# A change to a kernel

A Trainium2 kernel in raw Bass. Each change is traced through the code before it is run; then its result is given, and at the end why.

## The inputs

From the reference program:

~~~python
D_MODEL = 1024
BATCH = 1
SEQ = 1024
DEPTH = 1
CHUNK = 64
D_MIX = D_MODEL
POOL_WIDTH = D_MIX // 2
POOL_WINDOWS = (2, 4, 8, 16)
POOL_GROUPS = len(POOL_WINDOWS)
POOL_CH = POOL_WIDTH // POOL_GROUPS
HEAD_DIM = 64
N_Q_HEADS = (D_MIX - POOL_WIDTH) // HEAD_DIM
N_KV_HEADS = 2
Q_PER_KV = N_Q_HEADS // N_KV_HEADS
WINDOW = 128
N_WIN_CHUNKS = WINDOW // CHUNK
D_FF = 4 * D_MODEL
Q_WIDTH = N_Q_HEADS * HEAD_DIM
KV_WIDTH = N_KV_HEADS * HEAD_DIM
IN_WIDTH = POOL_WIDTH + Q_WIDTH + 2 * KV_WIDTH
NORM_EPS = 1e-6
MASK_VALUE = -1e30
kernel_name = "hybrid_pool_swa_sink_alibi_trunk"
_drawn_inputs = setup_inputs
def setup_inputs(seed: int = 0) -> dict:
    key = jax.random.key(seed)
    ks = jax.random.split(key, 12)
    f32 = jnp.float32
    x = jax.random.normal(ks[0], (BATCH, SEQ, D_MODEL), f32)
    norm1_g = 1.0 + 0.05 * jax.random.normal(ks[1], (DEPTH, D_MODEL), f32)
    w_in = jax.random.normal(ks[2], (DEPTH, D_MODEL, IN_WIDTH), f32) * D_MODEL ** -0.5
    pool_w = jax.random.normal(ks[3], (DEPTH, POOL_GROUPS, POOL_CH, POOL_CH), f32) * POOL_CH ** -0.5
    pool_scale = 1.0 + 0.1 * jax.random.normal(ks[4], (DEPTH, POOL_WIDTH), f32)
    q_norm_g = 1.0 + 0.05 * jax.random.normal(ks[5], (DEPTH, HEAD_DIM), f32)
    k_norm_g = 1.0 + 0.05 * jax.random.normal(ks[6], (DEPTH, HEAD_DIM), f32)
    sinks = 0.5 * jax.random.normal(ks[7], (DEPTH, N_Q_HEADS), f32)
    w_out = jax.random.normal(ks[8], (DEPTH, D_MIX, D_MODEL), f32) * D_MIX ** -0.5
    norm2_g = 1.0 + 0.05 * jax.random.normal(ks[9], (DEPTH, D_MODEL), f32)
    w_up = jax.random.normal(ks[10], (DEPTH, D_MODEL, D_FF), f32) * D_MODEL ** -0.5
    w_down = jax.random.normal(ks[11], (DEPTH, D_FF, D_MODEL), f32) * D_FF ** -0.5
    return {"x": x, "norm1_g": norm1_g, "w_in": w_in, "pool_w": pool_w,
            "pool_scale": pool_scale, "q_norm_g": q_norm_g, "k_norm_g": k_norm_g,
            "sinks": sinks, "w_out": w_out, "norm2_g": norm2_g,
            "w_up": w_up, "w_down": w_down}
def setup_inputs(seed=0):
    import zlib
    import numpy as np
    out = dict(_drawn_inputs(seed))
    spreads = {}
    factors = {'q_norm_g': 7.525, 'k_norm_g': 7.373, 'sinks': 8.0}
    for name, (base, spread) in spreads.items():
        noise = np.random.default_rng([zlib.crc32(name.encode()), seed]).standard_normal(out[name].shape)
        drawn = base * np.exp(spread * noise) if base else spread * noise
        out[name] = __import__('jax').numpy.asarray(drawn.astype(out[name].dtype))
    for name, factor in factors.items():
        out[name] = (out[name] * factor).astype(out[name].dtype)
    return out
~~~

## The kernel

This version passes the check below. Parts that the changes do not touch are left out, as marked.

~~~python
import concourse.bass as bass
from concourse import mybir
from contextlib import ExitStack
F32 = mybir.dt.float32
F32R = mybir.dt.float32r
BF16 = mybir.dt.bfloat16
ALU = mybir.AluOpType
ACT = mybir.ActivationFunctionType
AX = mybir.AxisListType
P = 128
BANK = 512
HI, LO = 0, 1
def hybrid_trunk(nc, x, x_T, columns, w_in, pool_w, w_out, norm2_g, w_up, w_down, out):
    SEQ, D = x.shape[1], x.shape[2]
    IN_W = w_in.shape[2]
    GROUPS = pool_w.shape[1]
    POOL_W = GROUPS * P
    HD = 64
    NQ = (IN_W - POOL_W - 2 * P) // HD
    D_FF = w_up.shape[2]
    CHUNK = HD
    Q_W = NQ * HD
    KT = D // P
    NT = SEQ // P
    NCH = 2 * NT
    PAIRS = NQ // 2
    WINDOWS = [2 << g for g in range(GROUPS)]
    HALO = WINDOWS[-1]
    EPS = 1e-6
    MASK = -1e30
    NF = D_FF // P
    NCK = NF // 2
    HALF = SEQ // 2
    KH = KT // 2
    ORDER = [h * KH + m for m in range(KH) for h in range(2)]
# ... lines 36 to 42 left out
    x1_keep = nc.dram_tensor("x1_keep", [NT, P, D], F32, kind="Internal").ap()
    h_keep = nc.dram_tensor("h_keep", [7, NCK, P, HALF], F32, kind="Internal").ap()
    with ExitStack() as ctx:
        def sem(name):
            return ctx.enter_context(nc.semaphore(name))
        base = nc.sbuf_base + -nc.sbuf_base % 64
        def place(name, kb, shape, dtype):
            t = nc.alloc_sbuf_tensor_at(name, shape, dtype, offset=base + kb * 1024)
            return t[tuple(slice(None) for _ in shape)]
        X_AT = {(0, 1): 0, (0, 0): 16, (1, 0): 32, (1, 1): 48}
        xs = {q: place(f"xs{q[0]}{q[1]}", kb, [P, 2, KH, HALF], F32R) for q, kb in X_AT.items()}
        def act(part, kh, t, parts=slice(0, P)):
            return xs[kh, t // KH][parts, part, :, (t % KH) * P:(t % KH + 1) * P]
        def act_f(part, kh, t, parts=slice(0, P)):
            return act(part, kh, t, parts).bitcast(F32)
        WGT = 2 * KT * IN_W
# ... lines 59 to 61 left out
        FREE = 16320
        mem = place("mem", 144, [P, FREE], F32)
        at = [0]
        def take(words):
            a = at[0]
            at[0] += words
            assert at[0] <= FREE
            return a
        def view(a, words):
            return mem[:, a:a + words]
        KV_W = 2 * P
        UB = HALO + P
# ... lines 74 to 103 left out
        W_OUT_SLOT = [0, 1, 2, 3, 4, 0, 1, 4]
# ... lines 105 to 115 left out
        NH = NQ + 2
# ... lines 117 to 120 left out
        pair = lambda: [small(PAIRS) for _ in range(2)]
        smax, neg_max, sink_gap, sink_exp, row_sum, denom, inv_den = (pair() for _ in range(7))
        t_op = {m: place(f"t_{m}", kb, [P, 2, KH, HALF], F32R) for m, kb in (("M6", 64), ("M4", 80), ("M5", 96))}
        t_pair = place("t_pair", 144, [P, KH, 4, KH, P], F32)
        ring = [place(f"ring{i}", kb, [P, 2, KH, P], F32R) for i, kb in enumerate((128, 132, 112, 116, 120, 124))]
        raw = [place(f"raw{i}", kb, [P, KT, 2 * P], F32) for i, kb in enumerate((176, 136))]
        w_diff = [place(f"w_diff{i}", 184 + 2 * i, [P, KH, P], F32) for i in range(2)]
        u_one, u_seven, u_two = ([place(f"{n}{i}", kb + 2 * i, [P, HALF], F32) for i in range(2)]
                                 for n, kb in (("u_one", 188), ("u_seven", 192), ("u_two", 196)))
        h_buf = place("h_buf", 144, [P, 9, HALF], F32)
        d_raw = {"B11": place("d_raw11", 64, [P, NCK, BANK], F32), "B12": place("d_raw12", 32, [P, NCK, BANK], F32),
                 "B22": place("d_raw22", 96, [P, NCK, BANK], F32)}
        d_raw["B21"] = d_raw["B12"]
        s_in = [place(f"s_in{i}", kb, [P, 2, HALF], F32) for i, kb in enumerate((200, 176, 180))]
        s_op = [place(f"s_op{i}", kb, [P, 2, 2, HALF], F32R) for i, kb in enumerate((16, 0, 136))]
        b_op = [place(f"b_op{i}", kb, [P, 2, 2, BANK], F32R) for i, kb in enumerate((24, 8, 128))]
        b_sum = [place(f"b_sum{i}", kb, [P, 2, BANK], F32) for i, kb in enumerate((184, 188))]
        bank = [ctx.enter_context(nc.psum_tensor(f"bank{i}", [P, BANK], F32)) for i in range(8)]
        KV_B, Q_B, U_B = 2, 3, 4
        XT_B = [[5, 6], [1, 7]]
        UT_B, QT_B, KT_B = 0, 1, 7
        MIX_B, SC_B, OUT_B = 0, [5, 6], 7
        TOK_B = [2, 3, 4, 0]
        cols_in, pool_map_in, x_tok_in = sem("cols_in"), sem("pool_map_in"), sem("x_tok_in")
        xT_in = [sem(f"xT_in{i}") for i in range(2)]
        resid_in = [sem(f"resid_in{i}") for i in range(NT)]
        norm2_in = sem("norm2_in")
        w_in_in = [sem(f"w_in_in{i}") for i in range(6)]
        w_out_in = [sem(f"w_out_in{i}") for i in range(5)]
        stored = sem("stored")
        x1_kept = [sem(f"x1_kept{m}") for m in range(KH)]
        raw_in = [sem(f"raw_in{i}") for i in range(2)]
        h_first_kept, h_rest_kept = sem("h_first_kept"), sem("h_rest_kept")
        d_in = {q: [sem(f"d_in_{q}_{i}") for i in range(8)] for q in ("B11", "B12", "B22", "B21")}
        s_in_landed = [sem(f"s_in_landed{i}") for i in range(3)]
        x1_back = [sem(f"x1_back{i}") for i in range(2)]
        zeroed, setup_pool, setup_dve, setup_done = sem("zeroed"), sem("setup_pool"), sem("setup_dve"), sem("setup_done")
        pads_ready = sem("pads_ready")
        sumsq_ready, var_ready, rinv_ready, x_norm_ready = sem("sumsq_ready"), sem("var_ready"), sem("rinv_ready"), sem("x_norm_ready")
        xT_done, xT_hi, xT_lo = sem("xT_done"), sem("xT_hi"), sem("xT_lo")
        w_in_hi, w_in_lo = sem("w_in_hi"), sem("w_in_lo")
        rows_hi, rows_lo = sem("rows_hi"), sem("rows_lo")
# ... lines 163 to 183 left out
        up_done, act_read, dve_read = sem("up_done"), sem("act_read"), sem("dve_read")
        relu_done, h_ready, h_sum = sem("relu_done"), sem("h_ready"), sem("h_sum")
        op_hi, op_lo, b_summed = sem("op_hi"), sem("op_lo"), sem("b_summed")
        dn_group, dn_done, dn_evac = sem("dn_group"), sem("dn_done"), sem("dn_evac")
        KV_COLS, Q_COLS, U_COLS = slice(POOL_W + Q_W, IN_W), slice(POOL_W, POOL_W + Q_W), slice(0, POOL_W)
        PIECES = {0: (KV_COLS, Q_COLS, U_COLS), 1: (slice(POOL_W, IN_W), U_COLS)}
        def w_pieces(k):
            return PIECES.get(k, (slice(0, IN_W),))
        def w_count(k, cols=U_COLS):
            done = sum(len(w_pieces(j)) for j in range(k))
            return done + 1 + min(i for i, c in enumerate(w_pieces(k)) if c.start <= cols.start and cols.stop <= c.stop)
        NTOK = 2 * NT
        FIRST_XT = [(0, 0), (0, 1), (1, 0), (1, 1)]
        UP = ("M1", "M7", "M6", "M4", "M5", "M2", "M3")
        X_OP = {"M1": xs[0, 0], "M2": xs[1, 0], "M3": xs[1, 1], "M7": xs[0, 1], **t_op}
        SEQ = ([(c, m) for c in range(2) for m in ("M1", "M2")] + [(c, "M7") for c in range(2)]
               + [(0, "M6"), (0, "M4"), (0, "M5"), (1, "M6"), (0, "M3"), (1, "M4"), (1, "M5"), (2, "M1"), (1, "M3")]
               + [(c, m) for c in range(2, NCK) for m in UP if (c, m) != (2, "M1")])
        N_UP = len(SEQ)
        PQR = ((3, 5, 2), (0, 6, 4))
        A22, E, A11, C, DD, SA, SB, A12, A21 = range(9)
        def done_at(c, m):
            return SEQ.index((c, m)) + 1
        def act_at(c, m):
            return sum(1 for d in SEQ[:done_at(c, m)] if d[1] in ("M1", "M7", "M6", "M3"))
        def xt_bank(T, i):
            return bank[XT_B[T % 2][i]]
        def xT_count(T, i):
            return FIRST_XT.index((T, i)) + 1 if T < 2 else 2 * T + i + 1
        def weight_block(n):
            c, m = SEQ[n]
            r = raw[c % 2]
            return {"M1": r[:, 0:KH, 0:P], "M6": r[:, 0:KH, 0:P], "M2": r[:, KH:KT, 0:P], "M3": r[:, KH:KT, 0:P],
                    "M5": r[:, 0:KH, P:2 * P], "M4": r[:, KH:KT, P:2 * P], "M7": w_diff[c % 2]}[m]
        DOWN = ((SA, "B11", None, None, ((1, 0, ALU.add), (1, 1, ALU.subtract))),
# ... lines 219 to 224 left out
        SUMMED = [p for p in range(7) if DOWN[p][2]]
        NG = NCK // 2
        DOWN_BANK = ((3, 5, 2, 1), (0, 6, 4, 7))
        def group_rows(q, g):
            return d_raw[q][:, 2 * g:2 * g + 2, :]
        def tile(t):
            return slice(t * P, (t + 1) * P)
        block = ctx.enter_context(nc.Block())
        @block.sync
        def _(sp):
            def load_xT(t):
                if t >= 2:
                    sp.wait_ge(xT_lo, xT_count(t - 2, 1))
                sp.dma_start(xT_slot[t % 2], x_T[t]).then_inc(xT_in[t % 2], 16)
            def load_x(t):
                if t >= 1:
                    sp.wait_ge(sumsq_ready, t)
                sp.dma_start(x_tok, x_t[t]).then_inc(x_tok_in, 16)
            def load_w_in(k):
                if k >= 6:
                    sp.wait_ge(w_in_lo, w_count(k - 6))
                sp.dma_start(w_in_stage[k % 6], w_in_k[k]).then_inc(w_in_in[k % 6], 16)
            def load_w_out(k):
                slot = W_OUT_SLOT[k]
                if slot in W_OUT_SLOT[:k]:
                    sp.wait_ge(rows_lo, W_OUT_SLOT.index(slot) + 1)
                dst, done = w_out_stage[slot], w_out_in[slot]
                if k < KT // 2:
                    sp.dma_start(dst, w_out_k[k]).then_inc(done, 16)
                else:
                    for s in range(2):
                        r = POOL_W + (s * PAIRS + k - KT // 2) * HD
                        sp.dma_start(dst[s * HD:(s + 1) * HD, :], w_out[0, r:r + HD, :]).then_inc(done, 16)
            def load_raw(c):
                sp.dma_start(raw[c % 2], w_up_k[:, :, c * 2 * P:(c + 1) * 2 * P]).then_inc(raw_in[c % 2], 16)
            def keep_x1(t):
                sp.wait_ge(tok_added, 2 * t + 2)
                sp.dma_start(x1_keep[ORDER[t]], resid[t]).then_inc(x1_kept[t // 2], 16)
            def keep_h(c):
                sp.wait_ge(h_sum, 5 * c + 3)
                sp.dma_start(h_keep[0:5, c].rearrange("i p n -> p i n"), h_buf[:, 0:5, :]).then_inc(h_first_kept, 16)
                sp.wait_ge(h_sum, 5 * c + 5)
                sp.dma_start(h_keep[5:7, c].rearrange("i p n -> p i n"), h_buf[:, 5:7, :]).then_inc(h_rest_kept, 16)
            def load_s(G):
                p, g = divmod(G, NG)
                if p == 0:
                    sp.wait_ge(h_rest_kept, 16 * (2 * g + 2))
                elif G == NG:
                    sp.wait_ge(h_first_kept, 16 * NCK)
                if G in (1, 2):
                    sp.wait_ge(w_lo, done_at(NCK - 2, "M3"))
                elif G >= 3:
                    sp.wait_ge(op_lo, 2 * (G - 3) + 1)
                sp.dma_start(s_in[G % 3], h_keep[DOWN[p][0], 2 * g:2 * g + 2].rearrange("j p n -> p j n")).then_inc(
                    s_in_landed[G % 3], 16)
            def load_d(q, g):
                i, k = int(q[1]) - 1, int(q[2]) - 1
                js = slice(2 * g, 2 * g + 2)
                sp.dma_start(d_raw[q][:, js, :], w_down_i[i][:, js, k * BANK:(k + 1) * BANK]).then_inc(d_in[q][g], 16)
            def bring_x1(t):
                sp.dma_start(resid[t], x1_keep[t]).then_inc(x1_back[t // KH], 16)
            def store_out(i, k):
                for st in range(KH):
                    t = KH * i + st
                    sp.dma_start(out_t[t][:, k * BANK:(k + 1) * BANK],
                                 resid[t][:, k * BANK:(k + 1) * BANK]).then_inc(stored, 16)
# ... lines 291 to 351 left out
            sp.wait_ge(up_done, N_UP)
            sp.wait_ge(dve_read, 3 * NCK)
            for G in range(5, 7 * NG):
                load_s(G)
                if G == 5:
                    for g in range(3):
                        load_d("B12", g)
                if 6 <= G < 11:
                    load_d("B12", G - 3)
                if G == 5:
                    sp.wait_ge(h_rest_kept, 16 * NCK)
                    sp.wait_ge(h_first_kept, 16 * NCK)
                    for m in range(KH):
                        sp.wait_ge(x1_kept[m], 32)
                if 5 <= G < 9:
                    bring_x1(KH + G - 5)
                if 10 <= G < 18:
                    load_d("B22", G - 10)
                if 15 <= G < 19:
                    bring_x1(G - 15)
                if 26 <= G < 34:
# ... lines 373 to 388 left out
        def _(pool):
            nc.gpsimd.memset(ident, 0.0).then_inc(setup_pool, 1)
            nc.gpsimd.memset(minus_half, -0.5).then_inc(setup_pool, 1)
            pool.wait_ge(setup_pool, 2)
            nc.gpsimd.affine_select(out=ident, in_=ident, compare_op=ALU.not_equal, fill=1.0, base=0,
                                    pattern=[[-1, P]], channel_multiplier=1).then_inc(setup_pool, 1)
            for s in range(2):
                pool.wait_ge(setup_pool, 3 + s)
                nc.gpsimd.iota(dist[s * HD:(s + 1) * HD, :], [[-1, P]], base=CHUNK, channel_multiplier=1,
                               allow_small_or_imprecise_dtypes=True).then_inc(setup_pool, 1)
            pool.wait_ge(setup_pool, 5)
            nc.gpsimd.iota(edge, [[0, GROUPS], [1, HALO]], base=1, channel_multiplier=0,
                           allow_small_or_imprecise_dtypes=True).then_inc(setup_pool, 1)
            pool.wait_ge(setup_pool, 6)
            def inverse_rms(T):
                pool.wait_ge(sumsq_ready, T + 1)
                nc.gpsimd.tensor_scalar(out=var[:, T:T + 1], in0=ssq[:, T:T + 1], scalar1=1.0 / D, scalar2=EPS,
                                        op0=ALU.mult, op1=ALU.add).then_inc(var_ready, 1)
                pool.wait_ge(var_ready, T + 1)
                nc.gpsimd.tensor_tensor(out=rinv[:, T:T + 1], in0=var[:, T:T + 1], in1=minus_half[:, 0:1],
                                        op=ALU.pow).then_inc(rinv_ready, 1)
            def window_sums(t):
                pool.wait_ge(u_T_ready, t + 1)
                if t == 0:
                    pool.wait_ge(pads_ready, 2)
                if t >= 1:
                    pool.wait_ge(mix_done, t)
                sums = [(win_a, 0, u_T, 0, 0, 1), (win_b, 0, win_a, 1, 1, 2),
                        (win_a, 2, win_b, 1, 2, 4), (win_b, 2, win_a, 3, 3, 8)]
                for n, (dst, d0, src, s0, g0, shift) in enumerate(sums):
                    cnt, lo = GROUPS - g0, 2 * shift - 1
                    if n:
                        pool.wait_ge(win_step, 4 * t + n)
                    nc.gpsimd.tensor_tensor(out=dst[:, d0:d0 + cnt, lo:UB], in0=src[:, s0:s0 + cnt, lo:UB],
                                            in1=src[:, s0:s0 + cnt, lo - shift:UB - shift],
                                            op=ALU.add).then_inc(win_step, 1)
            def head_squares(t):
                pool.wait_ge(q_copied, t + 1)
                pool.wait_ge(kv_copied, t + 1)
                qk = qkv[:, 0:Q_W + P]
                nc.gpsimd.tensor_tensor(out=squares, in0=qk, in1=qk, op=ALU.mult).then_inc(squares_ready, 1)
            def head_inverse_rms(t):
                pool.wait_ge(h_ssq_ready, t + 1)
                nc.gpsimd.tensor_scalar(out=h_var, in0=h_ssq, scalar1=1.0 / HD, scalar2=EPS,
                                        op0=ALU.mult, op1=ALU.add).then_inc(h_var_ready, 1)
                pool.wait_ge(h_var_ready, t + 1)
                nc.gpsimd.tensor_tensor(out=h_rinv, in0=h_var, in1=minus_half, op=ALU.pow).then_inc(h_rinv_ready, 1)
            def weight_sums(c, first=True, last=True):
                r = raw[c % 2]
                w11, w12, w21, w22 = (r[:, k:k + KH, f:f + P] for f in (0, P) for k in (0, KH))
                if first:
                    pool.wait_ge(raw_in[c % 2], 16 * (c // 2 + 1))
                    if c >= 2:
                        pool.wait_ge(w_lo, done_at(c - 2, "M7"))
                    nc.gpsimd.tensor_tensor(out=w_diff[c % 2], in0=w11, in1=w21, op=ALU.subtract).then_inc(w_diff_ready, 1)
                    pool.wait_ge(w_diff_ready, c + 1)
                    nc.gpsimd.tensor_tensor(out=w21, in0=w21, in1=w22, op=ALU.add).then_inc(w_one_ready, 1)
                if last:
                    pool.wait_ge(w_one_ready, c + 1)
                    pool.wait_ge(w_lo, done_at(c, "M1"))
                    nc.gpsimd.tensor_tensor(out=w11, in0=w21, in1=w11, op=ALU.subtract).then_inc(w_two_ready, 1)
                    pool.wait_ge(w_two_ready, c + 1)
                    pool.wait_ge(w_lo, done_at(c, "M2"))
                    nc.gpsimd.tensor_tensor(out=w12, in0=w12, in1=w11, op=ALU.subtract).then_inc(w_four_ready, 1)
            inverse_rms(0)
# ... lines 454 to 470 left out
                    weight_sums(0, first=False)
                    weight_sums(1, last=False)
            weight_sums(1, first=False)
            def down_sum(G):
                p, g = divmod(G, NG)
                _, qa, qb, op, _ = DOWN[p]
                pool.wait_ge(d_in[qa][g], 16)
                pool.wait_ge(d_in[qb][g], 16)
                if G == SUMMED[0] * NG:
                    pool.wait_ge(h_first_kept, 16 * NCK)
                pool.wait_ge(op_lo, 2 * (G - 1))
                nc.gpsimd.tensor_tensor(out=b_sum[G % 2], in0=group_rows(qa, g), in1=group_rows(qb, g),
                                        op=op).then_inc(b_summed, 1)
            for c in range(2, NCK):
                weight_sums(c)
            for p in SUMMED:
                for g in range(NG):
                    down_sum(p * NG + g)
        @block.scalar
        def _(sc):
            def sum_squares(T, src):
                if T >= 1:
                    sc.wait_ge(sumsq_ready, T)
                nc.scalar.activation(junk, src, ACT.Square, accum_out=ssq[:, T:T + 1]).then_inc(sumsq_ready, 1)
            def sum_squares_x(t):
                sc.wait_ge(x_tok_in, 16 * (t + 1))
                sum_squares(t, x_tok)
            def sum_squares_x1(t):
                sc.wait_ge(tok_added, 2 * t + 2)
                sum_squares(NT + t, resid[t])
            def x_high(t, halves=range(2)):
                for i in halves:
                    sc.wait_ge(xT_in[t % 2], 16 * (t // 2 + 1))
                    nc.scalar.activation(act(HI, i, t), xT_slot[t % 2][:, KH * i:KH * i + KH, :], ACT.Copy).then_inc(xT_hi, 1)
            def xT_high(T):
# ... lines 506 to 513 left out
                for i in ((1,) if paired else range(2)):
                    sc.wait_ge(xT_done, 2 * (T - NT) + i + 1)
                    src = xt_bank(T, i)[:, :].rearrange("p (k n) -> p k n", k=4)
                    nc.scalar.activation(act(HI, i, t), src, ACT.Copy).then_inc(xT_hi, 1)
                if paired:
                    m = (T - NT) // 2
                    sc.wait_ge(t_step, 4 * m + 1)
                    nc.scalar.activation(act(HI, 0, t), t_pair[:, m, 3], ACT.Copy).then_inc(xT_hi, 1)
            def split_w_in(k, pieces):
                for i in pieces:
                    cols = w_pieces(k)[i]
                    sc.wait_ge(w_in_in[k % 6], 16 * (k // 6 + 1))
                    nc.scalar.activation(w_in_s[:, k, HI, cols], w_in_stage[k % 6][:, cols], ACT.Copy,
                                         scale=g1[:, k:k + 1]).then_inc(w_in_hi, 1)
            def split_w_out(k):
                sc.wait_ge(in_done, KT * (NT - 1) + (2 * D * (k + 1) - 1) // (2 * IN_W) + 1)
                sc.wait_ge(w_out_in[W_OUT_SLOT[k]], w_out_count(k))
                nc.scalar.activation(w_out_s[:, k, HI, :], w_out_stage[W_OUT_SLOT[k]], ACT.Copy).then_inc(rows_hi, 1)
            def w_out_count(k):
                return sum(16 if j < KT // 2 else 32 for j in range(k + 1) if W_OUT_SLOT[j] == W_OUT_SLOT[k])
            def copy_kv(t):
                if t >= 1:
                    sc.wait_ge(values_ready, t)
                    sc.wait_ge(uT_done, t)
                    sc.wait_ge(kT_done, t)
                sc.wait_ge(kv_done, t + 1)
                sc.wait_ge(rinv_ready, t + 1)
                nc.scalar.activation(qkv[:, Q_W:Q_W + KV_W], bank[KV_B][:, 0:KV_W], ACT.Copy,
                                     scale=rinv[:, t:t + 1]).then_inc(kv_copied, 1)
            def copy_q(t):
                sc.wait_ge(q_done, t + 1)
                nc.scalar.activation(qkv[:, 0:Q_W].rearrange("p (t s d) -> p s t d", s=2, t=PAIRS),
                                     bank[Q_B][:, :].rearrange("p (s t d) -> p s t d", s=2, t=PAIRS),
                                     ACT.Copy, scale=rinv[:, t:t + 1]).then_inc(q_copied, 1)
            def copy_u(t):
                sc.wait_ge(in_done, KT * (t + 1))
                nc.scalar.activation(u_tok, bank[U_B][:, :], ACT.Copy, scale=rinv[:, t:t + 1]).then_inc(u_copied, 1)
            def evac_u(t):
                if t == 0:
                    sc.wait_ge(pads_ready, 2)
                sc.wait_ge(uT_done, t + 1)
                if t >= 1:
                    sc.wait_ge(pooled_ready, t)
                    sc.wait_ge(u_T_ready, t)
                    nc.scalar.activation(u_T[:, :, 0:HALO], u_T[:, :, P:P + HALO], ACT.Copy).then_inc(halo_ready, 1)
                    sc.wait_ge(halo_ready, t)
                nc.scalar.activation(u_T[:, :, HALO:UB], bank[UT_B][:, :].rearrange("p (g n) -> p g n", g=GROUPS),
                                     ACT.Copy).then_inc(u_T_ready, 1)
            def evac_qk(t):
                if t == 0:
                    sc.wait_ge(setup_done, 4)
                sc.wait_ge(qT_done, t + 1)
                nc.scalar.activation(q_T, bank[QT_B][:, :].rearrange("p (t c i) -> p c t i", t=PAIRS, c=2), ACT.Copy,
                                     scale=q_gain).then_inc(q_T_ready, 1)
                sc.wait_ge(kT_done, t + 1)
                nc.scalar.activation(keys_T[:, CHUNK + t * P:CHUNK + (t + 1) * P], bank[KT_B][:, 0:P], ACT.Copy,
                                     scale=k_gain).then_inc(keys_ready, 1)
            def evac_probs(t):
                for s in range(2):
                    sc.wait_ge(pT_done, 2 * t + s + 1)
                    if t >= 1:
                        sc.wait_ge(pv_done, t)
                    nc.scalar.activation(probs_T[s], bank[SC_B[s]][:, :], ACT.Copy).then_inc(pT_copied, 1)
            def mix_high(t):
                sc.wait_ge(mix_done, t + 1)
                for g in range(GROUPS):
                    nc.scalar.activation(act(HI, 0, t)[:, g, :], bank[MIX_B][:, g * P:(g + 1) * P], ACT.Copy,
                                         scale=pool_sc[:, g:g + 1]).then_inc(mix_hi, 1)
            def attention_high(t):
                sc.wait_ge(pv_done, t + 1)
                src = bank[OUT_B][:, :].rearrange("p (c t i) -> p t c i", c=2, t=PAIRS)
                nc.scalar.activation(act(HI, 1, t).rearrange("p t (c i) -> p t c i", c=2), src, ACT.Copy).then_inc(att_hi, 1)
            def exponentials(t, kv_heads=(0, 1)):
                for s in kv_heads:
                    n = 2 * t + s
                    sc.wait_ge(negmax_ready, n + 1)
                    for b in range(4):
                        nc.scalar.activation(scores[s][:, b, :], scores[s][:, b, :], ACT.Exp,
                                             bias=neg_max[s][:, b:b + 1],
                                             accum_out=row_sum[s][:, b:b + 1]).then_inc(exp_done, 1)
                    sc.wait_ge(gap_ready, n + 1)
                    nc.scalar.activation(sink_exp[s], sink_gap[s], ACT.Exp).then_inc(exp_done, 1)
            def split_w(n):
# ... lines 597 to 601 left out
                if n < 2:
                    sc.wait_ge(in_done, KT * NT)
                elif n < 6:
                    sc.wait_ge(tok_done, 2 * NT)
                else:
                    sc.wait_ge(up_done, n - 5)
                nc.scalar.activation(ring[n % 6][:, HI], weight_block(n), ACT.Copy).then_inc(w_hi, 1)
            def split_t(m):
                sc.wait_ge(t_step, 4 * KH)
                src = t_pair[:, :, ("M5", "M6", "M4").index(m)].rearrange("p m k n -> p k m n")
                nc.scalar.activation(t_op[m][:, HI].rearrange("p k (m n) -> p k m n", n=P), src, ACT.Copy).then_inc(t_hi, 1)
            def square(h):
                nc.scalar.activation(h_buf[:, h, :], h_buf[:, h, :], ACT.Square).then_inc(h_ready, 1)
            def keep_part(c, m):
                src, dst, freed = {"M1": (PQR[c % 2][0], u_one, 3), "M7": (PQR[c % 2][1], u_seven, 2),
                                   "M6": (PQR[c % 2][0], u_two, 1)}[m]
                sc.wait_ge(up_done, done_at(c, m))
                if c >= 2:
                    sc.wait_ge(dve_read, 3 * (c - 2) + freed)
                if m == "M1" and c == 0:
                    sc.wait_ge(rows_lo, KT)
                if m == "M6" and c == 0:
                    sc.wait_ge(xT_done, 2 * NT)
                nc.scalar.activation(dst[c % 2], bank[src][:, :], ACT.Copy).then_inc(act_read, 1)
            def added_z(c, i):
                h = (A12, A22, A11)[i]
                sc.wait_ge(dve_read, 3 * c + i + 1)
                nc.scalar.activation(h_buf[:, h, :], h_buf[:, h, :], ACT.Relu).then_inc(relu_done, 1)
                sc.wait_ge(relu_done, 3 * c + i + 1)
                square(h)
            def chained_z(c):
                sc.wait_ge(up_done, done_at(c, "M3"))
                sc.wait_ge(h_sum, 5 * c)
                nc.scalar.activation(h_buf[:, A21, :], bank[PQR[c % 2][0]][:, :], ACT.Relu).then_inc(act_read, 1)
                sc.wait_ge(act_read, act_at(c, "M3"))
                square(A21)
            def split_operands(G):
                p, g = divmod(G, NG)
                if G < 3:
                    sc.wait_ge(up_done, done_at(NCK - 1, ("M1", "M7", "M5")[G]))
                    if G == 2:
                        sc.wait_ge(w_lo, N_UP)
                elif (G - 2) % NG == 0:
                    sc.wait_ge(dn_done, 4 * ((G - 2) // NG))
                else:
                    sc.wait_ge(dn_group, (G - 3) // NG * (NG - 1) + (G - 3) % NG + 1)
                sc.wait_ge(s_in_landed[G % 3], 16 * (G // 3 + 1))
                nc.scalar.activation(s_op[G % 3][:, HI], s_in[G % 3], ACT.Copy).then_inc(op_hi, 1)
                if p in SUMMED:
                    sc.wait_ge(b_summed, SUMMED.index(p) * NG + g + 1)
                    src = b_sum[G % 2]
                else:
                    sc.wait_ge(d_in[DOWN[p][1]][g], 16)
                    src = group_rows(DOWN[p][1], g)
                nc.scalar.activation(b_op[G % 3][:, HI], src, ACT.Copy).then_inc(op_hi, 1)
            sc.dma_start(cols, columns).then_inc(cols_in, 16)
            x_high(0, (0,))
# ... lines 659 to 742 left out
        def _(dve):
            def x_low(t, halves=range(2)):
                for i in halves:
                    dve.wait_ge(xT_hi, xT_count(t, i))
                    nc.vector.tensor_tensor(out=act(LO, i, t), in0=xT_slot[t % 2][:, KH * i:KH * i + KH, :],
                                            in1=act_f(HI, i, t), op=ALU.subtract).then_inc(xT_lo, 1)
            def xT_low(T):
                t = ORDER[T - NT]
                paired = T % 2 == 1
                for i in ((1,) if paired else range(2)):
                    dve.wait_ge(xT_hi, 2 * T + (1 if paired else i + 1))
                    src = xt_bank(T, i)[:, :].rearrange("p (k n) -> p k n", k=4)
                    nc.vector.tensor_tensor(out=act(LO, i, t), in0=src, in1=act_f(HI, i, t),
                                            op=ALU.subtract).then_inc(xT_lo, 1)
                if paired:
                    dve.wait_ge(xT_hi, 2 * T + 2)
                    nc.vector.tensor_tensor(out=act(LO, 0, t), in0=t_pair[:, (T - NT) // 2, 3], in1=act_f(HI, 0, t),
                                            op=ALU.subtract).then_inc(xT_lo, 1)
            def x_combine(m):
                T = NT + 2 * m + 1
# ... lines 763 to 775 left out
            def normed_x1(t):
                T = NT + t
                dve.wait_ge(rinv_ready, T + 1)
                dve.wait_ge(xT_done, 2 * t)
                dve.wait_ge(tok_added, 2 * t + 2)
                if t == 0:
                    dve.wait_ge(norm2_in, 16)
                nc.vector.scalar_tensor_tensor(out=x_norm, in0=resid[t], scalar=rinv[:, T:T + 1], in1=norm2_row,
                                               op0=ALU.mult, op1=ALU.mult).then_inc(x_norm_ready, 1)
            def split_w_in(k, pieces):
                for i in pieces:
                    cols = w_pieces(k)[i]
                    dve.wait_ge(w_in_hi, w_count(k, cols))
                    nc.vector.scalar_tensor_tensor(out=w_in_s[:, k, LO, cols], in0=w_in_stage[k % 6][:, cols],
                                                   scalar=g1[:, k:k + 1], in1=w_in_s[:, k, HI, cols].bitcast(F32),
                                                   op0=ALU.mult, op1=ALU.subtract).then_inc(w_in_lo, 1)
            def split_w_out(k):
                dve.wait_ge(rows_hi, k + 1)
                nc.vector.tensor_tensor(out=w_out_s[:, k, LO, :], in0=w_out_stage[W_OUT_SLOT[k]],
                                        in1=w_out_s[:, k, HI, :].bitcast(F32), op=ALU.subtract).then_inc(rows_lo, 1)
# ... lines 796 to 808 left out
            def place_values(t):
                dve.wait_ge(kv_copied, t + 1)
                v = qkv[:, Q_W + P:Q_W + KV_W]
                nc.vector.tensor_copy(values[:, t % 4, 1, :], v)
                nc.vector.tensor_copy(values[HD:P, t % 4, 0, :], v[0:HD, :])
                nc.vector.tensor_copy(values[0:HD, (t + 1) % 4, 0, :], v[HD:P, :]).then_inc(values_ready, 1)
            def head_sums(t):
                dve.wait_ge(squares_ready, t + 1)
                nc.vector.reduce_sum(h_ssq, squares.rearrange("p (h d) -> p h d", d=HD), axis=AX.X).then_inc(h_ssq_ready, 1)
            def head_norm(t):
                dve.wait_ge(h_rinv_ready, t + 1)
                qk = qkv[:, 0:Q_W + P].rearrange("p (h d) -> p h d", d=HD)
                scale = h_rinv.rearrange("p (h a) -> p h a", a=1).to_broadcast([P, NH, HD])
                nc.vector.tensor_tensor(out=qk, in0=qk, in1=scale, op=ALU.mult).then_inc(qk_ready, 1)
            def softmax_head(t, kv_heads=(0, 1)):
                for s in kv_heads:
# ... lines 825 to 834 left out
                    else:
                        both = slopes.rearrange("p (c t) j -> p c t j", c=1).to_broadcast([P, 2, 2, P])
                        nc.vector.tensor_tensor(out=dst, in0=src, in1=both, op=ALU.add).then_inc(biased, 1)
                    dve.wait_ge(biased, n + 1)
                    nc.vector.reduce_max(smax[s], scores[s], axis=AX.X).then_inc(max_ready, 1)
# ... lines 840 to 858 left out
            def mix_low(t):
                dve.wait_ge(mix_hi, GROUPS * (t + 1))
                for g in range(GROUPS):
                    nc.vector.scalar_tensor_tensor(out=act(LO, 0, t)[:, g, :], in0=bank[MIX_B][:, g * P:(g + 1) * P],
                                                   scalar=pool_sc[:, g:g + 1], in1=act_f(HI, 0, t)[:, g, :],
                                                   op0=ALU.mult, op1=ALU.subtract).then_inc(mix_lo, 1)
            def attention_low(t):
                dve.wait_ge(att_hi, t + 1)
                src = bank[OUT_B][:, :].rearrange("p (c t i) -> p t c i", c=2, t=PAIRS)
                hi, lo = (part.rearrange("p t (c i) -> p t c i", c=2) for part in (act_f(HI, 1, t), act(LO, 1, t)))
                nc.vector.tensor_tensor(out=lo, in0=src, in1=hi, op=ALU.subtract).then_inc(att_lo, 1)
            def add_out(G, bank_of_out, t, dh):
                dve.wait_ge(tok_done, G + 1)
                dst = resid[t][:, dh * BANK:(dh + 1) * BANK]
                nc.vector.tensor_tensor(out=dst, in0=bank_of_out[:, :], in1=dst, op=ALU.add).then_inc(tok_added, 1)
            def add_x1(t):
                dve.wait_ge(resid_in[t], 16)
                for dh in range(2):
                    add_out(2 * t + dh, bank[TOK_B[(2 * t + dh) % 4]], t, dh)
            def w_low(n):
                dve.wait_ge(w_hi, n + 1)
                nc.vector.tensor_tensor(out=ring[n % 6][:, LO], in0=weight_block(n), in1=ring[n % 6][:, HI].bitcast(F32),
                                        op=ALU.subtract).then_inc(w_lo, 1)
            def t_low(m):
                dve.wait_ge(t_hi, ("M6", "M4", "M5").index(m) + 1)
                src = t_pair[:, :, ("M5", "M6", "M4").index(m)].rearrange("p m k n -> p k m n")
                hi, lo = (t_op[m][:, part].rearrange("p k (m n) -> p k m n", n=P) for part in (HI, LO))
                nc.vector.tensor_tensor(out=lo, in0=src, in1=hi.bitcast(F32), op=ALU.subtract).then_inc(t_lo, 1)
            def add_z(c, i):
                src, kept, h = ((PQR[c % 2][1], u_two, A12), (PQR[c % 2][0], u_seven, A22),
                                (PQR[c % 2][2], u_one, A11))[i]
                dve.wait_ge(up_done, done_at(c, ("M4", "M5", "M2")[i]))
                dve.wait_ge(act_read, act_at(c, ("M6", "M7", "M1")[i]))
                if i == 0:
                    dve.wait_ge(h_sum, 5 * c)
                    if c == 0:
                        dve.wait_ge(t_lo, 3)
                elif i == 1:
                    dve.wait_ge(h_first_kept, 16 * c)
                nc.vector.tensor_tensor(out=h_buf[:, h, :], in0=bank[src][:, :], in1=kept[c % 2],
                                        op=ALU.add).then_inc(dve_read, 1)
            def h_add(c, out, a, b, op, squares_at):
                dve.wait_ge(h_ready, 4 * c + squares_at)
                if out in (E, C, DD):
                    if c:
                        dve.wait_ge(h_first_kept, 16 * c)
                elif c:
                    dve.wait_ge(h_rest_kept, 16 * c)
                nc.vector.tensor_tensor(out=h_buf[:, out, :], in0=h_buf[:, a, :], in1=h_buf[:, b, :],
                                        op=op).then_inc(h_sum, 1)
            def operands_low(G):
                p, g = divmod(G, NG)
                dve.wait_ge(op_hi, 2 * G + 1)
                nc.vector.tensor_tensor(out=s_op[G % 3][:, LO], in0=s_in[G % 3], in1=s_op[G % 3][:, HI].bitcast(F32),
                                        op=ALU.subtract).then_inc(op_lo, 1)
                src = b_sum[G % 2] if p in SUMMED else group_rows(DOWN[p][1], g)
                dve.wait_ge(op_hi, 2 * G + 2)
                nc.vector.tensor_tensor(out=b_op[G % 3][:, LO], in0=src, in1=b_op[G % 3][:, HI].bitcast(F32),
                                        op=ALU.subtract).then_inc(op_lo, 1)
            def add_product(p, st):
                dve.wait_ge(dn_done, 4 * p + st + 1)
                outs = DOWN[p][4]
                for n, (i, k, op) in enumerate(outs):
                    dst = resid[KH * i + st][:, k * BANK:(k + 1) * BANK]
                    ins = nc.vector.tensor_tensor(out=dst, in0=dst, in1=bank[DOWN_BANK[p % 2][st]][:, :], op=op)
                    if n == len(outs) - 1:
                        ins.then_inc(dn_evac, 1)
            dve.wait_ge(setup_pool, 6)
            steps = [0]
            def step(ins):
                steps[0] += 1
                ins.then_inc(setup_dve, 1)
                dve.wait_ge(setup_dve, steps[0])
# ... lines 932 to 938 left out
            def window_edges():
                for g, w in enumerate(WINDOWS):
                    step(nc.vector.tensor_scalar(out=edge[:, g, :], in0=edge[:, g, :], scalar1=float(w), scalar2=None,
                                                 op0=ALU.min))
                step(nc.vector.reciprocal(edge, edge))
                for g, w in enumerate(WINDOWS):
                    step(nc.vector.tensor_scalar(out=edge[:, g, :], in0=edge[:, g, :], scalar1=float(w), scalar2=None,
                                                 op0=ALU.mult))
# ... lines 947 to 1062 left out
            for G in range(2, 7 * NG):
                operands_low(G)
                p, g = divmod(G - 2, NG)
                if p >= 1 and g < 4:
                    if p in (1, 3) and g == 0:
                        dve.wait_ge(x1_back[1 if p == 1 else 0], 16 * KH)
                    add_product(p - 1, g)
            for st in range(4):
                add_product(6, st)
        @block.tensor
        def _(pe):
            def passes(out_ap, lhs, rhs, first, last, chained=False):
                nc.tensor.matmul(out_ap, lhs[HI], rhs[HI], start=first, stop=False, skip_group_check=chained)
                nc.tensor.matmul(out_ap, lhs[HI], rhs[LO], start=False, stop=False, skip_group_check=chained)
                return nc.tensor.matmul(out_ap, lhs[LO], rhs[HI], start=False, stop=last, skip_group_check=chained)
            def transpose_x(T):
                pe.wait_ge(x_norm_ready, T - NT + 1)
                pe.wait_ge(xT_lo, 2 * T)
                if T == NT + 1:
                    pe.wait_ge(att_lo, NT)
                if T >= NT + 2:
                    pe.wait_ge(t_step, 4 * ((T - NT) // 2))
                for i in range(2):
                    for k in range(4):
                        last = nc.tensor.transpose(xt_bank(T, i)[:, k * P:(k + 1) * P],
                                                   x_norm[:, (4 * i + k) * P:(4 * i + k + 1) * P], ident)
                    last.then_inc(xT_done, 1)
# ... lines 1090 to 1154 left out
            def transpose_probs(t):
                for c in range(2):
                    pe.wait_ge(probs_ready, PAIRS * (2 * t + c + 1))
                    for pr in range(PAIRS):
                        last = nc.tensor.transpose(bank[SC_B[c]][:, pr * P:(pr + 1) * P], scores[c][:, pr, :], ident)
                    last.then_inc(pT_done, 1)
            def mix(t):
                pe.wait_ge(pooled_ready, t + 1)
                pe.wait_ge(u_T_ready, t + 1)
                if t == 0:
                    pe.wait_ge(pool_map_in, 16)
                windows = [win_a[:, 0, :], win_b[:, 0, :], win_a[:, 2, :], win_b[:, 2, :]]
                for g in range(GROUPS):
                    last = nc.tensor.matmul(bank[MIX_B][:, g * P:(g + 1) * P], pool_map[:, g, :],
                                            windows[g][:, HALO:UB], start=True, stop=True)
                last.then_inc(mix_done, 1)
# ... lines 1171 to 1186 left out
            def attend(t):
                pe.wait_ge(values_ready, t + 1)
                if t + 1 < NT:
                    pe.wait_ge(keys_ready, t + 2)
                pe.wait_ge(pT_copied, 2 * t + 2)
                for c in range(2):
                    cols = slice(c * 2 * P, (c + 1) * 2 * P)
                    for s in range(2):
                        half = slice(s * HD, (s + 1) * HD)
                        last = nc.tensor.matmul(bank[OUT_B][half, cols], values[:, t % 4, c, half], probs_T[s][:, cols],
                                                start=True, stop=True)
                last.then_inc(pv_done, 1)
# ... lines 1199 to 1235 left out
            def up(n):
# ... lines 1237 to 1247 left out
                if c == 0:
                    pe.wait_ge(xT_lo, 4 * NT - 2 if m in ("M1", "M2") else 4 * NT)
                    if m in t_op:
                        pe.wait_ge(t_lo, ("M6", "M4", "M5").index(m) + 1)
                if m == "M1" and c >= 2:
                    pe.wait_ge(act_read, act_at(c - 2, "M3"))
                elif m == "M7" and c >= 2:
                    pe.wait_ge(dve_read, 3 * (c - 2) + 1)
# ... lines 1256 to 1259 left out
                elif m in ("M6", "M4", "M5"):
                    pe.wait_ge(act_read, act_at(c, {"M6": "M1", "M4": "M7", "M5": "M6"}[m]))
                pe.wait_ge(w_lo, n + 1)
                for k in range(KH):
# ... lines 1264 to 1267 left out
            def down(p, g):
                G = p * NG + g
# ... lines 1270 to 1273 left out
                for j, st in tiles:
                    if g == 0 and j == 0 and p >= 2:
                        pe.wait_ge(dn_evac, 4 * (p - 2) + st + 1)
                    if G in (0, NG) and j == 0 and st == 0:
                        pe.wait_ge(dve_read, 3 * (NCK if G else NCK - 1))
                        pe.wait_ge(act_read, 4 * (NCK if G else NCK - 1))
                    last = passes(bank[DOWN_BANK[p % 2][st]][:, :],
                                  [s_op[G % 3][:, part, j, st * P:(st + 1) * P] for part in (HI, LO)],
# ... lines 1282 to 1294 left out
_INS = ["x", "x_T", "columns", "w_in", "pool_w", "w_out", "norm2_g", "w_up", "w_down"]
def kernel(**inputs):
# ... lines 1297 to 1301 left out
    twice = lambda a: np.tile(np.asarray(a)[0], 2)[:, None]
# ... lines 1303 to 1306 left out
    laid["columns"] = np.concatenate(
        [np.asarray(inputs["norm1_g"]).reshape(-1, P).T, np.asarray(inputs["pool_scale"]).reshape(-1, P).T,
         twice(inputs["q_norm_g"]), twice(inputs["k_norm_g"]),
         np.concatenate([np.tile(sinks[i::2], (P // 2, 1)) for i in range(2)])], axis=1)
    arrays, args = {}, []
    for name in _INS:
        a = np.ascontiguousarray(laid[name])
        arrays[f"in_{name}"] = a
        args.append(nc.dram_tensor(f"in_{name}", a.shape, mybir.dt.from_np(a.dtype), kind="ExternalInput").ap())
    shape = arrays["in_x"].shape
    args.append(nc.dram_tensor("out_x", shape, F32, kind="ExternalOutput").ap())
# ... lines 1318 to 1321 left out
~~~

## The check

Each version is built for the chip and then run in the instruction-level simulator with its race detector on. The run must end, and the outputs must be finite and agree with the reference within bounds. A version can fail by a data race, a semaphore race, a deadlock, NaN or inf, wrong values, a read of memory that it has not written, or a refusal by the build. The simulator fills memory that was never written with NaN and refuses most reads of bytes that still belong to an earlier tile. The race detector takes semaphore waits and drains, with what follows from them, as order. Queue order serves between TensorE's matmuls and transposes, except in the row-tile case below; on another engine it does not order a compute instruction's write after an earlier compute instruction's read, whatever the distance. It also counts as data races, when nothing orders them, two engines on one PSUM bank and 32-partition quadrant, reads included; two matmuls from different row tiles of one tiling mode into one bank and quadrant; and two Pool instructions in which different Q7 cores both read or both write the same 16 partitions, the cores being counted from each operand's start partition. A wait on an engine's compute instruction covers its earlier compute instructions. Most reads of SBUF or PSUM bytes last written under another tensor's name are refused, padding included.

## Change 1, to the kernel above

~~~diff
--- before.py
+++ after.py
@@ -127,7 +127,8 @@
         w_diff = [place(f"w_diff{i}", 184 + 2 * i, [P, KH, P], F32) for i in range(2)]
         u_one, u_seven, u_two = ([place(f"{n}{i}", kb + 2 * i, [P, HALF], F32) for i in range(2)]
                                  for n, kb in (("u_one", 188), ("u_seven", 192), ("u_two", 196)))
-        h_buf = place("h_buf", 144, [P, 9, HALF], F32)
+        h_mid = place("h_mid", 158, [P, 2, HALF], F32)
+        h_set = [place(f"h_set{i}", kb, [P, 7, HALF], F32) for i, kb in enumerate((144, 162))]
         d_raw = {"B11": place("d_raw11", 64, [P, NCK, BANK], F32), "B12": place("d_raw12", 32, [P, NCK, BANK], F32),
                  "B22": place("d_raw22", 96, [P, NCK, BANK], F32)}
         d_raw["B21"] = d_raw["B12"]
@@ -202,6 +203,8 @@
         N_UP = len(SEQ)
         PQR = ((3, 5, 2), (0, 6, 4))
         A22, E, A11, C, DD, SA, SB, A12, A21 = range(9)
+        def h_row(c, h):
+            return h_set[c % 2][:, h, :] if h < 7 else h_mid[:, h - 7, :]
         def done_at(c, m):
             return SEQ.index((c, m)) + 1
         def act_at(c, m):
@@ -262,9 +265,9 @@
                 sp.dma_start(x1_keep[ORDER[t]], resid[t]).then_inc(x1_kept[t // 2], 16)
             def keep_h(c):
                 sp.wait_ge(h_sum, 5 * c + 3)
-                sp.dma_start(h_keep[0:5, c].rearrange("i p n -> p i n"), h_buf[:, 0:5, :]).then_inc(h_first_kept, 16)
+                sp.dma_start(h_keep[0:5, c].rearrange("i p n -> p i n"), h_set[c % 2][:, 0:5, :]).then_inc(h_first_kept, 16)
                 sp.wait_ge(h_sum, 5 * c + 5)
-                sp.dma_start(h_keep[5:7, c].rearrange("i p n -> p i n"), h_buf[:, 5:7, :]).then_inc(h_rest_kept, 16)
+                sp.dma_start(h_keep[5:7, c].rearrange("i p n -> p i n"), h_set[c % 2][:, 5:7, :]).then_inc(h_rest_kept, 16)
             def load_s(G):
                 p, g = divmod(G, NG)
                 if p == 0:
@@ -610,8 +613,8 @@
                 sc.wait_ge(t_step, 4 * KH)
                 src = t_pair[:, :, ("M5", "M6", "M4").index(m)].rearrange("p m k n -> p k m n")
                 nc.scalar.activation(t_op[m][:, HI].rearrange("p k (m n) -> p k m n", n=P), src, ACT.Copy).then_inc(t_hi, 1)
-            def square(h):
-                nc.scalar.activation(h_buf[:, h, :], h_buf[:, h, :], ACT.Square).then_inc(h_ready, 1)
+            def square(c, h):
+                nc.scalar.activation(h_row(c, h), h_row(c, h), ACT.Square).then_inc(h_ready, 1)
             def keep_part(c, m):
                 src, dst, freed = {"M1": (PQR[c % 2][0], u_one, 3), "M7": (PQR[c % 2][1], u_seven, 2),
                                    "M6": (PQR[c % 2][0], u_two, 1)}[m]
@@ -626,15 +629,15 @@
             def added_z(c, i):
                 h = (A12, A22, A11)[i]
                 sc.wait_ge(dve_read, 3 * c + i + 1)
-                nc.scalar.activation(h_buf[:, h, :], h_buf[:, h, :], ACT.Relu).then_inc(relu_done, 1)
+                nc.scalar.activation(h_row(c, h), h_row(c, h), ACT.Relu).then_inc(relu_done, 1)
                 sc.wait_ge(relu_done, 3 * c + i + 1)
-                square(h)
+                square(c, h)
             def chained_z(c):
                 sc.wait_ge(up_done, done_at(c, "M3"))
                 sc.wait_ge(h_sum, 5 * c)
-                nc.scalar.activation(h_buf[:, A21, :], bank[PQR[c % 2][0]][:, :], ACT.Relu).then_inc(act_read, 1)
+                nc.scalar.activation(h_row(c, A21), bank[PQR[c % 2][0]][:, :], ACT.Relu).then_inc(act_read, 1)
                 sc.wait_ge(act_read, act_at(c, "M3"))
-                square(A21)
+                square(c, A21)
             def split_operands(G):
                 p, g = divmod(G, NG)
                 if G < 3:
@@ -893,18 +896,18 @@
                     dve.wait_ge(h_sum, 5 * c)
                     if c == 0:
                         dve.wait_ge(t_lo, 3)
-                elif i == 1:
-                    dve.wait_ge(h_first_kept, 16 * c)
-                nc.vector.tensor_tensor(out=h_buf[:, h, :], in0=bank[src][:, :], in1=kept[c % 2],
+                elif i == 1 and c >= 2:
+                    dve.wait_ge(h_first_kept, 16 * (c - 1))
+                nc.vector.tensor_tensor(out=h_row(c, h), in0=bank[src][:, :], in1=kept[c % 2],
                                         op=ALU.add).then_inc(dve_read, 1)
             def h_add(c, out, a, b, op, squares_at):
                 dve.wait_ge(h_ready, 4 * c + squares_at)
                 if out in (E, C, DD):
-                    if c:
-                        dve.wait_ge(h_first_kept, 16 * c)
-                elif c:
-                    dve.wait_ge(h_rest_kept, 16 * c)
-                nc.vector.tensor_tensor(out=h_buf[:, out, :], in0=h_buf[:, a, :], in1=h_buf[:, b, :],
+                    if c >= 2:
+                        dve.wait_ge(h_first_kept, 16 * (c - 1))
+                elif c >= 2:
+                    dve.wait_ge(h_rest_kept, 16 * (c - 1))
+                nc.vector.tensor_tensor(out=h_row(c, out), in0=h_row(c, a), in1=h_row(c, b),
                                         op=op).then_inc(h_sum, 1)
             def operands_low(G):
                 p, g = divmod(G, NG)
~~~

### Trace

1. The diff, in order.
 - Placement: `h_buf` (9 rows at 144) becomes `h_mid` (2 rows at 158) and `h_set[0]`, `h_set[1]` (7 rows each, at 144 and 162).
 - `h_row(c, h)`: rows 0 to 6 go to `h_set[c % 2]`; rows 7 and 8 (`A12`, `A21`) go to `h_mid`.
 - `keep_h`: both DMAs read `h_set[c % 2]`. Their semaphores `h_first_kept` and `h_rest_kept` are unchanged.
 - `square`, `added_z`, `chained_z`: operands through `h_row`.
 - `add_z`, i == 1: wait `16 * c` becomes `16 * (c - 1)`, only for c >= 2.
 - `h_add`: the same relaxation on both semaphores, operands through `h_row`.

2. Space. One row is 512 * 4 = 2 KiB. `h_set[0]` is 144 to 158, `h_mid` 158 to 162 and `h_set[1]` 162 to 176. `raw[0]` starts at 176 and `raw[1]` is 136 to 144. `w_diff` starts at 184. No printed tensor of the up phase except `t_pair` (4 * 4 * 4 * 128 * 4 = 32 KiB, 144 to 176) meets the new 14 KiB. The top is no higher than that of `mem`. Space closes.

3. Can `h_set[1]` overwrite live bytes of `t_pair`? Its first write is DVE's `add_z(1, 1)` into `A22`. `add_z(0, 0)` has `dve.wait_ge(t_lo, 3)` and comes earlier in DVE's count (`dve_read` is counted as 3c + i + 1). Each `t_low(m)` waits `t_hi`, so `t_lo` at 3 means all `split_t` reads on ACT and all `t_low` reads are complete, with the `t_pair[:, m, 3]` reads before them. What occupied 162 to 176 before `t_pair` had to be finished before `t_pair` was written; `x_combine` is partly left out, but its ordering is not altered. Closed by the `t_lo` wait.

4. After the up phase, does something land in 162 to 176 too early? `bring_x1` starts at G == 5, after `sp.wait_ge(h_rest_kept, 16 * NCK)` and `sp.wait_ge(h_first_kept, 16 * NCK)`. Both are full totals, 256 for NCK = 16, so no mixture of increments can satisfy them early. Every `h_set` read by DMA is done, and `h_sum` 5 * 16 preceded the last keep, so the `h_mid` reads by DVE are done too. The place of `resid` is left out, but these waits cover either place.

5. Are the rows written under the right name? For c = 1, `A22` and `A11` come from `add_z`, and `E`, `C`, `DD`, `SA`, `SB` from `h_add`, all through `h_row(1, .)`. `keep_h(1)` reads rows 0:5 after `h_sum` 8 and rows 5:7 after `h_sum` 10. The three first sums `E, C, DD` are the ones tied to `h_first_kept`. The sums' call order is left out; it is not changed. Dtypes and engines are those of the old row accesses, all SBUF F32 or a PSUM source. Legal.

6. `h_mid` stays single. `add_z(c, 0)` waits `h_sum` 5 * c, so for c = 1 it waits for 5, after all sums of c = 0, the last readers of `A12`. `chained_z(c)` also waits `h_sum` 5 * c before it writes `A21`. The squares precede the sums through `h_ready`. Closed for first, middle (c = 8, 40) and last (c = 15, 75) trips.

7. Now the reuse of `h_set[c % 2]`. At c = 2, `add_z(2, 1)` overwrites `A22` of `h_set[0]`, which `keep_h(0)`'s first DMA reads. The wait is `h_first_kept >= 16`. At c = 8 it is 112, meant to cover DMAs 0 to 6; at c = 15 it is 224, meant to cover 0 to 13. The arithmetic is right if the increments arrive DMA by DMA. Question: can DMA c - 1 add to the semaphore before DMA c - 2 is complete?

8. Take c = 2. First DMA 0 is issued after `h_sum >= 3`. First DMA 1 is issued after `h_sum >= 8`. Reaching 8 needs `h_add(1, .)` for `E`, `C`, `DD`; with c = 1 these now wait only on `h_ready`, because the condition is `c >= 2`. `add_z(1, 1)` has no keep wait either. SP, between the two, waits in `keep_h` only on `h_sum` 5 and 8, which are DVE's counts. So DMA 0 need not be complete when DMA 1 goes out. Both increment `h_first_kept`.

9. Does the common queue order them? The Trainium skill's page "DMA: Bandwidth & Descriptors" states that completion is not FIFO per issuing engine. It also warns that two DMAs in flight on one semaphore let early engine completions of the later one fill the count of the earlier. Each DMA adds 16 as up to 16 separate +1 writes. With, for example, 12 from DMA 0 and 4 from DMA 1 the value is 16, and four engines may still be reading `h_set[0]`.

10. In the former code, was this closed? `h_add(1, E)` waited `h_first_kept >= 16` before `h_sum` could reach 8, so DMA 1 could be issued only after DMA 0 had completed. One transfer at most was in flight per semaphore. The removed wait was therefore also the separator of increments, and nothing in the new printed lines replaces it.

11. Middle trip, c = 8: `add_z(8, 1)` waits 112. DMA 7 is issued after `h_sum >= 38`, which needs only `h_first_kept >= 96`, that is DMAs 0 to 5. DMAs 6 and 7 can be in flight together. The last trip, 224, is the same with DMAs 13 and 14, and either can raise the count from 208 to 224.

12. `h_rest_kept` was relaxed alike: `h_add(c, SA or SB)` waits `16 * (c - 1)`, and rest DMAs c - 2 and c - 1 can be in flight together. A further reader is `load_s` with p == 0, `sp.wait_ge(h_rest_kept, 16 * (2 * g + 2))`. For G = 0 it waits 32; whether a later rest DMA is already issued there depends on SP's left-out loop. Lines 291 to 351 might also hold a wait separating the keeps, but no printed line does, and the diff adds none.

13. Weighing. Space, names, the `t_pair` overlap, `h_mid` and the return of x1 are closed. The fault met first is the partial wait at c = 2 on `h_first_kept`, which increments of two unordered DMAs can meet. An overwrite of an `h_set` during the DMA's read is its consequence, on some schedules only; the ambiguous wait exists on every schedule. There is no cycle, since the waits only became weaker, and values would usually come out right. The forecast is a semaphore race.

Verdict before the run: it fails with a semaphore race (chance of passing: 8 in 100).

### Result

The version failed with a semaphore race.

~~~text
SemaphoreRace: DVE (I-3896) waits for semaphore $132 h_first_kept >= 224, which can be met by SP (I-271) (incremented it to 224) and also by SP (I-275) (incremented it to 240): on hardware the wait may pass after either.
~~~

## Trying a fix

Steps 8 to 11 found it: `h_first_kept >= 224` is `add_z` or `h_add` at c = 15, 224 ends `keep_h(13)`, and 240 ends `keep_h(14)`. `h_rest_kept` was relaxed likewise (step 12). Separating the transfers in `keep_h` retains both row sets and their relaxed DVE waits.

~~~diff
--- before.py
+++ after.py
@@ -266,6 +266,10 @@
             def keep_h(c):
                 sp.wait_ge(h_sum, 5 * c + 3)
+                if c:
+                    sp.wait_ge(h_first_kept, 16 * c)
                 sp.dma_start(h_keep[0:5, c].rearrange("i p n -> p i n"), h_set[c % 2][:, 0:5, :]).then_inc(h_first_kept, 16)
                 sp.wait_ge(h_sum, 5 * c + 5)
+                if c:
+                    sp.wait_ge(h_rest_kept, 16 * c)
                 sp.dma_start(h_keep[5:7, c].rearrange("i p n -> p i n"), h_set[c % 2][:, 5:7, :]).then_inc(h_rest_kept, 16)
             def load_s(G):
~~~

Before transfer c goes out, SP waits for exactly the 16 * c increments of transfers 0 to c - 1. Each uncounted increment then follows those that a partial DVE wait, or `load_s`, counted. SP waits only for DMAs already issued, so no cycle arises, and no space changes. The left-out SP loop and a hidden overlap in 162 to 176 are the remaining risks; both look small. Chance of passing: 89 in 100.

The patched version passed the check.

The run confirms the separation: no DVE wait now has an increment that can fill it early; the patched version was not run on a chip. It cures the fault and keeps both row sets. Given up is the overlap of one trip's keep with the next trip's keep of the same part, and SP holds its later work meanwhile. The `h_rest_kept` wait was not tested alone, and no message names that semaphore.

## Why change 1 failed

The deciding rule is in the message and in the Trainium skill's "DMA: Bandwidth & Descriptors": when two DMAs in flight share a semaphore, a wait for less than their full total does not show that the earlier one has landed. Before the change, `h_add` waited `16 * c` before `h_sum` could release the next keep.

A chip could be harmed (not run): DVE may overwrite `h_set[1]` while DMA 13 still reads it, and wrong rows reach `h_keep`.

The trace in hindsight. Steps 8 to 10 decided it. The recounts hold: 256 for the full total, 38 and 96 for DMA 7, 224 for c = 15.

Step 13 is off in its place: "The fault met first is the partial wait at c = 2". The message names the 224 wait, c = 15; why that trip is the one reported is not shown.

Step 12's doubt about lines 291 to 351 is settled for `h_first_kept` at the reported trip, since no hidden wait separated DMAs 13 and 14. `h_rest_kept` is not named by the message; the patched version separates those transfers too. What `load_s` meets at G = 0 in the failing version stays open, resting on left-out lines.

To carry over. When a wait on a DMA semaphore is relaxed, as a second buffer allows, check whether the old wait also kept the transfers on that semaphore one at a time; if two can now be in flight, a partial count proves neither complete.
